# A change to a kernel

A Trainium2 kernel in Tile for eight cores. Each change is traced through the code before it is run; then its result is given, and at the end why.

## The inputs

From the reference program:

~~~python
D_MODEL = 2048
BATCH = 1
SEQ = 128
DEPTH = 1
DEC_BATCH = 1
DEC_SEQ = 512
PAST_LEN = 256
GRID_W = 64
HEAD_DIM = 128
ATTN_WIDTH = D_MODEL // 2
NA_HEADS = ATTN_WIDTH // HEAD_DIM
POOL_WIDTH = D_MODEL - ATTN_WIDTH
POOL_GROUPS = 4
POOL_GROUP_WIDTH = POOL_WIDTH // POOL_GROUPS
POOL_WINDOWS = (2, 4, 8, 16)
MIX_WIDTH = ATTN_WIDTH + POOL_WIDTH
IN_WIDTH = 3 * ATTN_WIDTH + POOL_WIDTH
WIN_R_MAX = 8
WIN_C = 16
STRIP_C = 2 * WIN_C
Q_BLOCK = 128
D_FF = ((8 * D_MODEL + 3 * 256 - 1) // (3 * 256)) * 256
EPS = 1e-6
NEG = -1e30
kernel_name = "hybrid_natten_poolmix_flow_step"
_drawn_inputs = setup_float32
def setup_float32(seed: int = 0) -> dict:
    key = jax.random.key(0)
    ks = jax.random.split(key, 24)
    f32 = jnp.float32
    def nrm(k, shape, scale):
        return jax.random.normal(k, shape, f32) * scale
    def gain(k, shape):
        return 1.0 + 0.05 * jax.random.normal(k, shape, f32)
    return {
        "x_prompt": nrm(ks[0], (BATCH, SEQ, D_MODEL), 1.0),
        "x_sample": nrm(ks[1], (DEC_BATCH, DEC_SEQ, D_MODEL), 1.0),
        "cache_k": nrm(ks[2], (DEC_BATCH, DEPTH, PAST_LEN, NA_HEADS, HEAD_DIM), 1.0),
        "cache_v": nrm(ks[3], (DEC_BATCH, DEPTH, PAST_LEN, NA_HEADS, HEAD_DIM), 1.0),
        "c": nrm(ks[4], (DEC_BATCH, D_MODEL), 1.0),
        "c_ctx": nrm(ks[5], (D_MODEL,), 1.0),
        "w_ada": nrm(ks[6], (DEPTH, D_MODEL, 6 * D_MODEL), 0.5 * D_MODEL ** -0.5),
        "b_ada": nrm(ks[7], (DEPTH, 6 * D_MODEL), 0.02),
        "norm1_g": gain(ks[8], (DEPTH, D_MODEL)),
        "w_in": nrm(ks[9], (DEPTH, D_MODEL, IN_WIDTH), D_MODEL ** -0.5),
        "q_norm_g": gain(ks[10], (DEPTH, HEAD_DIM)),
        "k_norm_g": gain(ks[11], (DEPTH, HEAD_DIM)),
        "rpb": nrm(ks[12], (DEPTH, NA_HEADS, 2 * WIN_R_MAX - 1, 2 * WIN_C - 1), 0.1),
        "w_pool": nrm(ks[13], (DEPTH, POOL_GROUPS, POOL_GROUP_WIDTH, POOL_GROUP_WIDTH), POOL_GROUP_WIDTH ** -0.5),
        "pool_scale": gain(ks[14], (DEPTH, POOL_WIDTH)),
        "out_norm_attn_g": gain(ks[15], (DEPTH, ATTN_WIDTH)),
        "out_norm_pool_g": gain(ks[16], (DEPTH, POOL_WIDTH)),
        "w_out": nrm(ks[17], (DEPTH, MIX_WIDTH, D_MODEL), MIX_WIDTH ** -0.5),
        "norm2_g": gain(ks[18], (DEPTH, D_MODEL)),
        "w_gate": nrm(ks[19], (DEPTH, D_MODEL, D_FF), D_MODEL ** -0.5),
        "w_up": nrm(ks[20], (DEPTH, D_MODEL, D_FF), D_MODEL ** -0.5),
        "w_down": nrm(ks[21], (DEPTH, D_FF, D_MODEL), D_FF ** -0.5),
    }
def setup_float32(seed=0):
    import zlib
    import numpy as np
    out = dict(_drawn_inputs(seed))
    spreads = {}
    factors = {'q_norm_g': 7.568,
     'rpb': 7.637,
     'pool_scale': 5.6,
     'out_norm_attn_g': 5.533,
     'out_norm_pool_g': 5.673,
     'norm2_g': 4.224}
    for name, (base, spread) in spreads.items():
        noise = np.random.default_rng([zlib.crc32(name.encode()), seed]).standard_normal(out[name].shape)
        drawn = base * np.exp(spread * noise) if base else spread * noise
        out[name] = __import__('jax').numpy.asarray(drawn.astype(out[name].dtype))
    for name, factor in factors.items():
        out[name] = (out[name] * factor).astype(out[name].dtype)
    return out
def setup_inputs():
    return {k: jnp.asarray(v).astype(jnp.bfloat16) for k, v in setup_float32(0).items()}
~~~

## The kernel

This version passes the check below.

~~~python
import numpy as np
import ml_dtypes
import concourse.bass as bass
import concourse.tile as tile
from concourse import mybir
BF = mybir.dt.bfloat16
F32 = mybir.dt.float32
AF = mybir.ActivationFunctionType
OP = mybir.AluOpType
AX = mybir.AxisListType
GROUPS = [list(range(8))]
EIGHT = ("core_a", "core_b", "hbm")
K = 1024
EPS = 1e-6
P2 = 48 * K
PH = 69 * K
P3 = 90 * K
P4 = 122 * K
P5 = 147 * K
KEYT = {0: [0, 1], 1: [0, 1, 2], 2: [1, 2, 3], 3: [2, 3]}
CHUNKS = ([4, 0, 1], [2, 3])
def input_shard_spec():
    return {
        "cache_k": (None, None, None, EIGHT, None),
        "cache_v": (None, None, None, EIGHT, None),
        "rpb": (None, EIGHT, None, None),
        "w_pool": (None, ("core_a", "core_b"), None, "hbm"),
        "pool_scale": (None, EIGHT),
        "out_norm_attn_g": (None, EIGHT),
        "out_norm_pool_g": (None, EIGHT),
        "w_out": (None, None, EIGHT),
        "norm2_g": (None, EIGHT),
        "w_gate": (None, None, EIGHT),
        "w_up": (None, None, EIGHT),
        "w_down": (None, None, EIGHT),
    }
def _bf(a):
    return np.ascontiguousarray(a).astype(ml_dtypes.bfloat16)
def _raw_pos():
    cb, r, c = np.meshgrid(np.arange(4), np.arange(8), np.arange(16), indexing="ij")
    return (r * 64 + cb * 16 + c).reshape(-1)
def _band(length, w):
    t = np.arange(length)
    lo = np.clip(t - w // 2, 0, length)
    hi = np.clip(t + w // 2, 0, length)
    m = np.zeros((length, length), np.float64)
    for i in range(length):
        m[lo[i]:hi[i], i] = 1.0 / (hi[i] - lo[i])
    return m - np.eye(length)
def _band_table():
    raw = _raw_pos()
    rows = []
    for core in range(8):
        w = (2, 4, 8, 16)[core // 2]
        s = _band(512, w)[np.ix_(raw, raw)].reshape(4, 128, 512)
        p = _band(128, w)
        rows.append(np.concatenate([s[0], s[1], s[2], s[3], p], axis=1))
    return _bf(np.stack(rows))
def _mask_tables():
    onehot = np.zeros((16, 128), np.float32)
    for q in range(128):
        onehot[q % 16, q] = 1.0
    mask = []
    for qb in range(4):
        for kt in KEYT[qb]:
            qc = qb * 16 + np.arange(16)[:, None]
            kc = kt * 16 + np.arange(16)[None, :]
            qs = np.clip(qc - 8, 0, 48)
            mask.append(np.where((kc >= qs) & (kc < qs + 16), 0.0, -1e30))
    return _bf(np.concatenate([onehot] + mask, axis=1))
def kernel(tc: tile.TileContext, ins: dict, outs: list) -> None:
    nc = tc.nc
    V, S, G, PE, SP = nc.vector, nc.scalar, nc.gpsimd, nc.tensor, nc.sync
    cc_np = np.zeros((128, 800), np.float32)
    cc_np[:, 0:128] = np.eye(128)
    cc_np[:, 128:256] = np.eye(128)[::-1]
    cc_np[0:16, 256:544] = _mask_tables().astype(np.float32)
    consts_np = _bf(cc_np)
    consts_np[:, 544:800] = np.ascontiguousarray(np.eye(128, dtype=np.float32)).view(ml_dtypes.bfloat16)
    consts = nc.inline_tensor(consts_np, name="c_all")
    band_c = nc.inline_tensor(_band_table(), name="c_band")
    zero_c = nc.inline_tensor(_bf(np.zeros((1, 512))), name="c_zero")
    rpb_pad = nc.dram_tensor("rpb_pad", [1, 512], BF)
    with (
        tc.sbuf_pool(name="arena", bufs=1) as ar,
        tc.sbuf_pool(name="keep", bufs=1) as kp,
        tc.psum_pool(name="psum", bufs=1) as pp,
    ):
        def at(off, shape, dt, name, bufs=1):
            return ar.tile(shape, dt, name=name, tag=name, offset=off, bufs=bufs)
        def small(shape, dt, name, bufs=1):
            return kp.tile(shape, dt, name=name, tag=name, bufs=bufs)
        def ps_big():
            return pp.tile([128, 1024], F32, name="ps_s", tag="s", bufs=2)
        def ps_po():
            return pp.tile([128, 512], F32, name="ps_po", tag="po", bufs=1)
        def ps_fill():
            return pp.tile([128, 512], F32, name="ps_fill", tag="fill", bufs=2)
        def ps_tp(shape=(128, 1024), dt=BF):
            return pp.tile(list(shape), dt, name="ps_tp", tag="tp", bufs=1)
        def gather(dst, src, stream):
            dst, src = dst.bitcast(F32), src.bitcast(F32)
            with tc.collective(replica_groups=GROUPS, shared_outs=[dst], sems=1, stream=stream) as cc:
                inc = cc.remote_dma_broadcast_einops(
                    dst, src, remote_sem=cc.sems[0], repeat="R p f -> S p R f")
                cc.wait_inc(cc.sems[0], inc, acquire=[dst])
                return cc.last_trigger
        S.preload_act_table_set("natural_log_exp_and_others")
        vecA = small([48, 128], BF, "vecA")
        S.dma_start(vecA[0:16, :], ins["c"][:].rearrange("o (k p) -> (o k) p", p=128))
        S.dma_start(vecA[16:32, :], ins["c_ctx"][:].rearrange("(k p) -> k p", p=128))
        cst = small([128, 800], BF, "cst")
        G.dma_start(cst[:], consts[:])
        ident = cst[:, 0:128]
        jrev = cst[:, 128:256]
        mk = cst[0:16, 256:544]
        identf = cst[:, 544:800].bitcast(F32)
        G.dma_start(vecA[32:48, :], ins["norm1_g"][:].rearrange("o (k p) -> (o k) p", p=128))
        pid = nc.partition_id()
        x80 = at(P4, [80, 2048], BF, "x80")
        SP.dma_start(x80[0:64, :], ins["x_sample"][0][bass.ds(pid * 64, 64), :])
        SP.dma_start(x80[64:80, :], ins["x_prompt"][0][bass.ds(pid * 16, 16), :])
        eps = small([128, 1], F32, "eps")
        V.memset(eps[:], EPS)
        onesf = small([128, 128], F32, "onesf")
        V.memset(onesf[:], 1.0)
        ones1 = small([128, 1], BF, "ones1")
        V.memset(ones1[:], 1.0)
        wada = ins["w_ada"][:].rearrange("o (k p) n -> (o p) k n", p=128)
        ada = {}
        def load_ada(j, parts=2):
            t = at(P3, [128, 16, 256], BF, "ada", bufs=4)
            ada[j] = t
            step = 16 // parts
            for h in range(parts):
                SP.dma_start(
                    t[:, h * step:(h + 1) * step, :],
                    wada[:, h * step:(h + 1) * step, bass.ds(pid * 256 + j * 2048, 256)],
                )
        load_ada(1)
        load_ada(0)
        rp = rpb_pad[:]
        G.dma_start(rp, zero_c[:])
        vecB = small([12, 128], BF, "vecB")
        vecC = small([7, 128], BF, "vecC")
        G.dma_start(
            vecB[0:12, :],
            ins["b_ada"][:].rearrange("o (j r t p) -> (o j) r t p", j=6, r=8, t=2)[:, bass.ds(pid, 1), :, :],
        )
        G.dma_start(vecC[0:2, :], ins["norm2_g"][:].rearrange("o (t p) -> (o t) p", p=128))
        for i, n in enumerate(["out_norm_attn_g", "pool_scale", "out_norm_pool_g", "q_norm_g", "k_norm_g"]):
            G.dma_start(vecC[2 + i:3 + i, :], ins[n][:])
        winu = ins["w_in"][:].rearrange("o (k p) n -> (o p) k n", p=128)
        w_qkv = at(P2, [128, 16, 384], BF, "w_qkv")
        w_u = at(P2 + 12 * K, [128, 16, 256], BF, "w_u")
        winq = ins["w_in"][:].rearrange("o (k p) (j n) -> (o p) k j n", p=128, j=4)
        def load_qkv(a, b):
            for j in range(3):
                SP.dma_start(w_qkv[:, a:b, j * 128:(j + 1) * 128],
                             winq[:, a:b, j, bass.ds(pid * 128, 128)])
        def gate(ap, src, eng=None):
            s3 = src.unsqueeze(2).to_broadcast(list(ap.shape)) if len(ap.shape) == 3 else src
            (V if eng is None else eng).tensor_copy(ap, s3)
        load_qkv(0, 2)
        SP.dma_start(rp[:, 16:16 + 465], ins["rpb"][:].rearrange("o h a b -> (o h) (a b)"))
        ptA = ps_tp((128, 48))
        PE.transpose(ptA[:, 0:32], vecA[0:32, :], cst[0:32, 0:32])
        cT = small([128, 48], F32, "cT")
        V.tensor_copy(cT[:, 0:32], ptA[:, 0:32])
        ce = small([128, 32], F32, "ce")
        V.tensor_scalar(ce[:], cT[:, 0:32], -80.0, None, OP.max)
        S.activation(ce[:], ce[:], AF.Exp, scale=-1.0)
        V.tensor_scalar(ce[:], ce[:], 1.0, None, OP.add)
        V.reciprocal(ce[:], ce[:])
        sc = small([128, 16, 2], BF, "sc")
        V.tensor_tensor(
            sc[:].rearrange("p k c -> p c k"),
            ce[:].rearrange("p (c k) -> p c k", c=2),
            cT[:, 0:32].rearrange("p (c k) -> p c k", c=2),
            OP.mult,
        )
        xn = at(P4 + 4 * K, [80, 2048], BF, "xn")
        r1 = small([80, 1], F32, "r1")
        S.activation(xn[:], x80[:], AF.Square, accum_out=r1[:])
        S.activation(r1[:], r1[:], AF.Ln, scale=1.0 / 2048, bias=eps[0:80, 0:1])
        S.activation(r1[:], r1[:], AF.Exp, scale=-0.5)
        V.tensor_scalar(xn[:], x80[:], r1[:, 0:1], None, OP.mult)
        payA = at(P4 + 10 * K + 768, [128, 16, 48], BF, "payA")
        payB = at(P4 + 9 * K + 512, [128, 514], BF, "payB")
        payBv = payB[:, 0:512].rearrange("p (k f) -> p k f", f=32)
        for half in range(2):
            tp = ps_tp() if half == 0 else pp.tile([128, 1024], BF, name="ps_fb", tag="fill", bufs=2)
            for kk in range(8):
                k = half * 8 + kk
                PE.transpose(tp[:, kk * 80:(kk + 1) * 80], xn[:, k * 128:(k + 1) * 128], cst[0:80, 0:80])
            tv = tp[:, 0:640].rearrange("p (k f) -> p k f", f=80)
            ks = slice(half * 8, half * 8 + 8)
            V.tensor_copy(payA[:, ks, 0:32], tv[:, :, 0:32])
            S.activation(payA[:, ks, 32:48], tv[:, :, 64:80], AF.Copy)
            V.tensor_copy(payBv[:, ks, :], tv[:, :, 32:64])
        hA = at(P4 + 12 * K + 512, [128, 8, 768], BF, "hA")
        hB = at(P4, [128, 8, 514], BF, "hB")
        hM = at(PH, [128, 16, 640], BF, "hM")
        gather(hA[:], payA[:].rearrange("p k f -> p (k f)"), "xA")
        ptB = ps_tp((128, 64))
        PE.transpose(ptB[:, 0:12], vecB[:], cst[0:12, 0:12])
        PE.transpose(ptB[:, 16:64], vecA[:], cst[0:48, 0:48])
        vb = small([128, 19], F32, "vb")
        V.tensor_copy(vb[:, 0:12], ptB[:, 0:12])
        V.tensor_copy(cT[:, 32:48], ptB[:, 48:64])
        adaS = small([128, 6, 2, 2], F32, "adaS")
        def ada_mm(*js):
            ps = ps_fill()
            for j in js:
                for t in range(2):
                    for k in range(16):
                        PE.matmul(ps[:, 4 * j + 2 * t:4 * j + 2 * t + 2], lhsT=ada[j][:, k, t * 128:(t + 1) * 128],
                                  rhs=sc[:, k, :], start=k == 0, stop=k == 15)
            a, n = min(js), len(js)
            V.tensor_tensor(
                adaS[:, a:a + n, :, :].rearrange("p j t c -> p (j t) c"),
                ps[:, 4 * a:4 * (a + n)].rearrange("p (q c) -> p q c", c=2),
                vb[:, 2 * a:2 * (a + n)].unsqueeze(2).to_broadcast([128, 2 * n, 2]), OP.add)
        ada_mm(1, 0)
        ev1 = small([128, 8, 8], F32, "ev1")
        gather(ev1[:], adaS[:, 0:2, :, :].rearrange("p j t c -> p (j t c)"), "e1")
        wt = small([128, 128], BF, "wt")
        V.tensor_scalar(wt[:], ident, adaS[:, 0, 0, 0:1], None, OP.mult)
        warm = ps_po()
        for i in range(10):
            PE.matmul(warm[:], lhsT=wt[:], rhs=cst[:, 0:512], start=True, stop=True)
        ptC = ps_tp((128, 8))
        PE.transpose(ptC[:, 0:7], vecC[:], cst[0:7, 0:7])
        V.tensor_copy(vb[:, 12:19], ptC[:, 0:7])
        qs = small([128, 1], F32, "qs")
        V.scalar_tensor_tensor(qs[:], vb[:, 17:18], 128.0 ** -0.5, vb[:, 18:19], OP.mult, OP.mult)
        psop = small([128, 1], F32, "psop")
        V.tensor_tensor(psop[:], vb[:, 15:16], vb[:, 16:17], OP.mult)
        s1 = small([128, 2, 16], F32, "s1")
        for c in range(2):
            V.scalar_tensor_tensor(
                s1[:, c, :].rearrange("p (r t) -> p r t", t=2),
                ev1[:, :, 4 + c:8:2], 1.0,
                cT[:, 32:48].rearrange("p (r t) -> p r t", t=2), OP.add, OP.mult)
        gate(w_qkv[0:1, 2:16, 0:384:128], adaS[0:1, 0, 0, 0:1])
        for (a, b) in ((2, 4), (4, 8), (8, 12), (12, 16)):
            load_qkv(a, b)
        hA4 = hA[:].rearrange("p r (k f) -> p r k f", f=48)
        hB4 = hB[:, :, 0:512].rearrange("p r (k f) -> p r k f", f=32)
        last = {}
        def after(inst, prior):
            tc.add_manual_dep(inst.ins, prior.ins.name, mybir.DependencyInfo(
                mybir.DependencyClass.NoSync, mybir.DependencyReason.DATA), reason="engine order")
        def modulate(dst, src, k, cnd, eng):
            scl = s1[:, cnd, k:k + 1]
            sft = ev1[:, k // 2, (k % 2) * 2 + cnd:(k % 2) * 2 + cnd + 1]
            if eng is V:
                last["V"] = V.tensor_scalar(dst, src, scl, sft, OP.mult, OP.add)
            else:
                last["S"] = S.activation(dst, src, AF.Identity, scale=scl, bias=sft)
        def modulate_pair(src4, k, t0, eng):
            modulate(hM[:, k, t0 * 128:t0 * 128 + 256].rearrange("p (b r c) -> p b r c", b=2, c=16),
                     src4[:, :, k, 0:32].rearrange("p r (b c) -> p b r c", b=2), k, 0, eng)
        def hview(t, k):
            return hM[:, k, t * 128:(t + 1) * 128]
        qT = at(P5 + 20 * K, [128, 5, 128], BF, "qT")
        kT = at(P5 + 20 * K + 1280, [128, 5, 128], BF, "kT")
        vt = at(P5 + 20 * K + 2560, [128, 5, 128], BF, "vt")
        pay_p = small([128, 650], BF, "pay_p")
        pay_kv = small([128, 258], BF, "pay_kv")
        def qkv_post(t, ps):
            junk = small([128, 128], BF, "junk", bufs=2)
            st = small([128, 2], F32, "st", bufs=2)
            i0 = S.activation(junk[:], ps[:, 0:128], AF.Square, accum_out=st[:, 0:1])
            after(i0, last["S"])
            S.activation(junk[:], ps[:, 128:256], AF.Square, accum_out=st[:, 1:2])
            S.activation(st[:], st[:], AF.Ln, scale=1.0 / 128, bias=eps[:, 0:1])
            S.activation(st[:], st[:], AF.Exp, scale=-0.5)
            qk = at(P5 + 24 * K, [128, 256], BF, "qk", bufs=2)
            i1 = V.tensor_scalar(qk[:, 0:128], ps[:, 0:128], st[:, 0:1], None, OP.mult)
            after(i1, last["V"])
            V.tensor_scalar(qk[:, 128:256], ps[:, 128:256], st[:, 1:2], None, OP.mult)
            S.activation(vt[:, t, :], ps[:, 256:384], AF.Copy)
            tp = ps_tp()
            PE.transpose(tp[:, 0:128], qk[:, 0:128], ident)
            PE.transpose(tp[:, 128:256], qk[:, 128:256], ident)
            V.tensor_copy(qT[:, t, :], tp[:, 0:128])
            V.tensor_scalar(kT[:, t, :], tp[:, 128:256], qs[:, 0:1], None, OP.mult)
            if t == 4:
                V.tensor_tensor(pay_kv[:, 0:128], qk[:, 128:256], kgb[:], OP.mult)
                V.tensor_copy(pay_kv[:, 128:256], vt[:, 4, :])
        pqs = ps_big()
        pq = {4: pqs[:, 0:512], 0: pqs[:, 512:1024], 1: ps_po()}
        for k in range(16):
            modulate(hM[:, k, 512:640].rearrange("p (r c) -> p r c", c=16), hA4[:, :, k, 32:48], k, 1, S)
            modulate_pair(hA4, k, 0, V)
            if k == 14:
                V.tensor_copy(payB[:, 512:514], hM[:, 14, 0:2])
                gather(hB[:], payB[:], "xB")
            for t in (4, 0, 1):
                PE.matmul(pq[t][:, 0:384], lhsT=hview(t, k), rhs=w_qkv[:, k, :], start=k == 0, stop=k == 15)
        for k in range(16):
            modulate_pair(hB4, k, 2, V if k % 3 < 2 else S)
        chunk = at(P5 + 27 * K, [128, 265], BF, "chunk")
        kgb = small([128, 128], BF, "kgb")
        kg_ap = ins["k_norm_g"][:]
        gate(w_u[0:1, 0:16:8, 0:1], hM[0:1, 15, 0:1])
        for h in range(2):
            SP.dma_start(
                w_u[:, 8 * h:8 * h + 8, :],
                winu[:, 8 * h:8 * h + 8, bass.ds((pid // 2) * 256 + 3072, 256)],
            )
        gate(kgb[0:1, 0:1], adaS[0:1, 0, 0, 0:1])
        SP.dma_start(kgb[:], bass.AP(kg_ap.tensor, 0, [[0, 128], [1, 128]]))
        ck = at(P5 + 28 * K, [128, 2, 128], BF, "ck")
        gate(ck[0:1, 0, 0:1], adaS[0:1, 0, 0, 0:1])
        SP.dma_start(ck[:], ins["cache_k"][:].rearrange("a b (t p) h d -> (a b p) t (h d)", p=128))
        cv = at(P5 + 28 * K + 512, [128, 2, 128], BF, "cv")
        gate(cv[0:1, 0, 0:1], adaS[0:1, 0, 0, 0:1])
        SP.dma_start(cv[:], ins["cache_v"][:].rearrange("a b (t p) h d -> (a b p) t (h d)", p=128))
        SP.dma_start(chunk[:], bass.AP(rp.tensor, 0, [[31, 8], [1, 16], [1, 265]]))
        load_ada(2)
        load_ada(4)
        band = at(P5 + 8 * K, [128, 2176], BF, "band")
        SP.dma_start(band[:], band_c[:][bass.ds(pid, 1), :, :].rearrange("o p f -> (o p) f"))
        wp = small([128, 2, 128], BF, "wp")
        gate(wp[0:1, 0, 0:1], adaS[0:1, 0, 0, 0:1])
        SP.dma_start(wp[:], ins["w_pool"][:].rearrange("a b (t p) e -> (a b p) t e", p=128))
        w_out = at(P5, [128, 16, 256], BF, "w_out")
        gate(w_out[0:1, 0, 0:1], hM[0:1, 15, 0:1])
        SP.dma_start(w_out[:], ins["w_out"][:].rearrange("o (k p) n -> (o p) k n", p=128))
        load_ada(3)
        xs = small([128, 5, 256], BF, "xs")
        xs_view = ins["x_sample"][0].rearrange("(r c) d -> r c d", c=64)
        for t in (4, 0, 1, 2, 3):
            if t == 4:
                SP.dma_start(xs[:, t, :], ins["x_prompt"][0][:, bass.ds(pid * 256, 256)])
            else:
                SP.dma_start(xs[:, t, :], xs_view[:, t * 16:(t + 1) * 16, bass.ds(pid * 256, 256)])
        pq2 = {2: ps_fill(), 3: ps_fill()}
        for t in (4, 0, 1):
            qkv_post(t, pq[t])
        ckT = at(P5 + 29 * K, [128, 256], BF, "ckT")
        tpc = ps_tp()
        for i in range(2):
            PE.transpose(tpc[:, i * 128:(i + 1) * 128], ck[:, i, :], ident)
        V.tensor_scalar(ckT[:], tpc[:, 0:256], vb[:, 17:18], 128.0 ** -0.5, OP.mult, OP.mult)
        for k in range(16):
            for t in (2, 3):
                PE.matmul(pq2[t][:, 0:384], lhsT=hview(t, k), rhs=w_qkv[:, k, :], start=k == 0, stop=k == 15)
        for t in (2, 3):
            qkv_post(t, pq2[t])
        wg = at(0, [128, 16, 704], BF, "wg")
        wu = at(22 * K, [128, 16, 704], BF, "wu")
        gsrc = ins["w_gate"][:].rearrange("o (k p) n -> (o p) k n", p=128)
        usrc = ins["w_up"][:].rearrange("o (k p) n -> (o p) k n", p=128)
        def load_gu(a, b, src=None):
            for (w, d) in ((wg, gsrc), (wu, usrc)):
                if src is not None:
                    gate(w[0:1, 0, a:a + 1], src)
                SP.dma_start(w[:, :, a:b], d[:, :, a:b])
        pay_a = [small([128, 390], BF, "pay_a0"), small([128, 260], BF, "pay_a1")]
        moff = {}
        o = 128
        for qb in range(4):
            moff[qb] = o
            o += 16 * len(KEYT[qb])
        def attention(t):
            ps = ps_big()
            if t == 4:
                nloc, n = 128, 128
                PE.matmul(ps[:, 0:128], lhsT=qT[:, 4, :], rhs=kT[:, 4, :], start=True, stop=True)
            else:
                kts = KEYT[t]
                nk = len(kts)
                nloc = nk * 128
                n = nloc + 256
                PE.matmul(ps[:, 0:nloc], lhsT=qT[:, t, :],
                          rhs=kT[:, kts[0]:kts[0] + nk, :], start=True, stop=False)
                b0 = 16 + (kts[0] - t) * 16
                c3 = chunk[:]
                bias_ap = bass.AP(c3.tensor, c3.offset + b0, [list(c3.ap[0]), [16, nk], [31, 8], [1, 16]])
                PE.matmul(ps[:, 0:nloc], lhsT=jrev, rhs=bias_ap, start=False, stop=False)
                m3 = mk
                mask_ap = bass.AP(m3.tensor, m3.offset + moff[t], [list(m3.ap[0]), [16, nk], [0, 8], [1, 16]])
                PE.matmul(ps[:, 0:nloc], lhsT=mk[:, 0:128], rhs=mask_ap, start=False, stop=True)
                if nk == 2:
                    PE.matmul(ps[:, nloc:nloc + 256], lhsT=qT[:, t, :], rhs=ckT[:], start=True, stop=True)
                else:
                    for i in range(2):
                        PE.matmul(ps[:, nloc + i * 128:nloc + (i + 1) * 128], lhsT=qT[:, t, :],
                                  rhs=ckT[:, i * 128:(i + 1) * 128], start=True, stop=True)
            nm = small([128, 2], F32, "nm", bufs=2)
            V.tensor_reduce(nm[:, 0:1], ps[:, 0:n], AX.X, OP.max, negate=True)
            p = at(P5 + 15 * K, [128, 640], BF, "p", bufs=2)
            S.activation(p[:, 0:n], ps[:, 0:n], AF.Exp, bias=nm[:, 0:1], accum_out=nm[:, 1:2])
            V.reciprocal(nm[:, 1:2], nm[:, 1:2])
            V.tensor_scalar(p[:, 0:n], p[:, 0:n], nm[:, 1:2], None, OP.mult)
            tp = ps_tp()
            nt = n // 128
            for i in range(nt):
                PE.transpose(tp[:, i * 128:(i + 1) * 128], p[:, i * 128:(i + 1) * 128], ident)
            pT = at(P5 + 17 * K + 512, [128, 640], BF, "pT", bufs=2)
            V.tensor_copy(pT[:, 0:n], tp[:, 0:n])
            po = ps_po()
            for i in range(nt):
                if i * 128 < nloc:
                    vv = vt[:, 4 if t == 4 else KEYT[t][i], :]
                else:
                    vv = cv[:, i - nloc // 128, :]
                PE.matmul(po[:, 0:128], lhsT=vv, rhs=pT[:, i * 128:(i + 1) * 128], start=i == 0, stop=i == nt - 1)
            ch = 0 if t in CHUNKS[0] else 1
            i = CHUNKS[ch].index(t)
            pay = pay_a[ch]
            S.activation(pay[:, i * 128:(i + 1) * 128], po[:, 0:128], AF.Copy, scale=vb[:, 14:15])
            sq = small([128, 128], BF, "sq", bufs=2)
            S.activation(sq[:], po[:, 0:128], AF.Square)
            pst = po[:, 256:512]
            PE.matmul(pst[:, 0:1], lhsT=sq[:], rhs=ones1[:], start=True, stop=True)
            so = len(CHUNKS[ch]) * 128 + 2 * i
            V.tensor_copy(pay[:, so:so + 2].bitcast(F32), pst[:, 0:1])
        eva = [at(P4 + 14 * K + 512, [128, 8, 390], BF, "eva0"), at(P4 + 20 * K + 768, [128, 8, 260], BF, "eva1")]
        evp = at(P4, [128, 8, 650], BF, "evp")
        for t in CHUNKS[0]:
            attention(t)
        gather(eva[0][:], pay_a[0][:], "e2a")
        load_gu(0, 256, pay_a[0][0:1, 388:390].bitcast(F32))
        ut = at(P5 + 12 * K + 512, [128, 5, 256], BF, "ut")
        def u_tile(t):
            ps = ps_fill()
            for k in range(16):
                PE.matmul(ps[:, 0:256], lhsT=hview(t, k), rhs=w_u[:, k, :], start=k == 0, stop=k == 15)
            S.activation(ut[:, t, :], ps[:, 0:256], AF.Copy)
        u_tile(4)
        u_tile(0)
        attention(2)
        u_tile(1)
        attention(3)
        gather(eva[1][:], pay_a[1][:], "e2b")
        u_tile(2)
        u_tile(3)
        dT = at(PH, [128, 2, 640], BF, "dT")
        for c in range(2):
            ps = ps_fill()
            for t in range(4):
                PE.matmul(ps[:, 0:512], lhsT=ut[:, t, c * 128:(c + 1) * 128],
                          rhs=band[:, t * 512:(t + 1) * 512], start=t == 0, stop=t == 3)
            if c == 0:
                S.activation(dT[:, c, 0:512], ps[:, 0:512], AF.Copy)
            else:
                V.tensor_copy(dT[:, c, 0:512], ps[:, 0:512])
        ps = ps_fill()
        for c in range(2):
            PE.matmul(ps[:, c * 128:(c + 1) * 128], lhsT=ut[:, 4, c * 128:(c + 1) * 128], rhs=band[:, 2048:2176],
                      start=True, stop=True)
        S.activation(dT[:, :, 512:640], ps[:, 0:256].rearrange("p (c f) -> p c f", c=2), AF.Copy)
        sqp = at(P5 + 25 * K, [128, 640], BF, "sqp")
        for (a, b) in ((0, 512), (512, 640)):
            ps = ps_fill()
            for c in range(2):
                PE.matmul(ps[:, 0:b - a], lhsT=wp[:, c, :], rhs=dT[:, c, a:b], start=c == 0, stop=c == 1)
            S.activation(sqp[:, a:b], ps[:, 0:b - a], AF.Square, scale=vb[:, 15:16])
            V.tensor_scalar(pay_p[:, a:b], ps[:, 0:b - a], psop[:, 0:1], None, OP.mult)
        pst = ps_fill()
        for t in range(5):
            PE.matmul(pst[:, t:t + 1], lhsT=sqp[:, t * 128:(t + 1) * 128], rhs=ones1[:], start=True, stop=True)
        V.tensor_copy(pay_p[:, 640:650].bitcast(F32), pst[:, 0:5])
        gather(evp[:], pay_p[:], "e2p")
        load_gu(256, 512, pay_p[0:1, 640:642].bitcast(F32))
        ada_mm(2, 4, 3)
        rowg = small([128, 2, 2, 256], F32, "rowg")
        def row_bcast(gi, j):
            ps = ps_fill()
            for c in range(2):
                for t in range(2):
                    dg = small([128, 128], F32, "dg", bufs=3)
                    V.tensor_scalar(dg[:], identf[:], adaS[:, j, t, c:c + 1], None, OP.mult)
                    PE.matmul(ps[:, (c * 2 + t) * 128:(c * 2 + t + 1) * 128], lhsT=onesf[:], rhs=dg[:],
                              start=True, stop=True)
            S.activation(rowg[:, gi, :, :], ps[:, 0:512].rearrange("p (c f) -> p c f", c=2), AF.Copy)
        row_bcast(0, 2)
        def warm_pe(lhsT, n):
            w = ps_po()
            for i in range(n):
                PE.matmul(w[:], lhsT=lhsT, rhs=cst[:, 0:512], start=True, stop=True)
        s2 = small([128, 2, 2], F32, "s2")
        for t in range(2):
            V.tensor_scalar(s2[:, t, :], adaS[:, 4, t, :], 1.0, vb[:, 12 + t:13 + t], OP.add, OP.mult)
        x1 = small([128, 5, 256], F32, "x1")
        pay3 = {t: small([128, 260], BF, "pay3_%d" % t) for t in (4, 0, 1, 2, 3)}
        ev3 = [at(P2, [128, 3, 8, 260], BF, "ev3a"), at(P2 + 12 * K + 512, [128, 2, 8, 260], BF, "ev3b")]
        for t in (1, 2, 3):
            V.memset(pay3[t][:, 128:258:129], 0.0)
        for t, cnd in ((4, 1), (0, 0)):
            V.tensor_copy(pay3[t][:, 128:258:129], adaS[:, 3, :, cnd])
        rP = small([128, 5], F32, "rP")
        V.tensor_reduce(rP[:], evp[:, :, 640:650].bitcast(F32).rearrange("p r t -> p t r"), AX.X, OP.add)
        S.activation(rP[:], rP[:], AF.Ln, scale=1.0 / 1024, bias=eps[:, 0:1])
        S.activation(rP[:], rP[:], AF.Exp, scale=-0.5)
        wA, wP = ps_big(), ps_big()
        pattn = {4: wA[:, 0:256], 0: wA[:, 256:512], 1: wA[:, 512:768]}
        ppool = {4: wP[:, 0:256], 0: wP[:, 512:768]}
        def attn_half(ch):
            toks = CHUNKS[ch]
            nt = len(toks)
            rA = small([128, 3], F32, "rA", bufs=2)
            V.tensor_reduce(
                rA[:, 0:nt], eva[ch][:, :, nt * 128:nt * 130].bitcast(F32).rearrange("p r t -> p t r"),
                AX.X, OP.add)
            S.activation(rA[:, 0:nt], rA[:, 0:nt], AF.Ln, scale=1.0 / 1024, bias=eps[:, 0:1])
            S.activation(rA[:, 0:nt], rA[:, 0:nt], AF.Exp, scale=-0.5)
            if ch == 1:
                f = ps_fill()
                pattn[2], pattn[3] = f[:, 0:256], f[:, 256:512]
            for i, t in enumerate(toks):
                for r in range(8):
                    PE.matmul(pattn[t], lhsT=eva[ch][:, r, i * 128:(i + 1) * 128], rhs=w_out[:, r, :],
                              start=r == 0, stop=r == 7)
            for i, t in enumerate(toks):
                cnd = 1 if t == 4 else 0
                ta = small([128, 256], F32, "ta", bufs=2)
                V.scalar_tensor_tensor(ta[:], pattn[t], rA[:, i:i + 1], rowg[:, 0, cnd, :], OP.mult, OP.mult)
                V.tensor_tensor(x1[:, t, :], ta[:], xs[:, t, :], OP.add)
        def pool_half(ch):
            if ch == 0:
                ppool[1] = ps_fill()[:, 0:256]
            else:
                f = ps_big()
                ppool[2], ppool[3] = f[:, 0:256], f[:, 512:768]
            for i, t in enumerate(CHUNKS[ch]):
                cnd = 1 if t == 4 else 0
                for r in range(8):
                    PE.matmul(ppool[t], lhsT=evp[:, r, t * 128:(t + 1) * 128], rhs=w_out[:, 8 + r, :],
                              start=r == 0, stop=r == 7)
                tb = at(P4 + 10 * K + 512, [128, 256], F32, "tb", bufs=2)
                V.scalar_tensor_tensor(tb[:], ppool[t], rP[:, t:t + 1], rowg[:, 0, cnd, :], OP.mult, OP.mult)
                x1b = small([128, 256], BF, "x1b", bufs=2)
                V.tensor_tensor(x1b[:], tb[:], x1[:, t, :], OP.add)
                tp = ps_tp()
                for dt_ in range(2):
                    PE.transpose(tp[:, dt_ * 128:(dt_ + 1) * 128], x1b[:, dt_ * 128:(dt_ + 1) * 128], ident)
                junk2 = small([128, 256], BF, "junk2", bufs=2)
                S.activation(junk2[:], x1b[:], AF.Square, accum_out=pay3[t][:, 258:260].bitcast(F32))
                S.activation(pay3[t][:, 0:128], tp[:, 0:128], AF.Copy, scale=s2[:, 0, cnd:cnd + 1])
                V.tensor_scalar(pay3[t][:, 129:257], tp[:, 128:256], s2[:, 1, cnd:cnd + 1], None, OP.mult)
                V.tensor_tensor(x1[:, t, :], tb[:], x1[:, t, :], OP.add)
                gather(ev3[ch][:, i], pay3[t][:], "e3%d" % t)
        attn_half(0)
        pool_half(0)
        warm_pe(pay3[1][:, 0:128], 8)
        load_gu(512, 704, pay3[1][0:1, 258:260].bitcast(F32))
        attn_half(1)
        pool_half(1)
        ev_kv = at(P4 + 20 * K, [128, 8, 258], BF, "ev_kv")
        V.tensor_copy(pay_kv[:, 256:258], pay3[3][:, 0:2])
        gather(ev_kv[:], pay_kv[:], "ekv")
        SP.dma_start(outs[2][0, 0].rearrange("t h d -> t (h d)"), ev_kv[:, :, 0:128])
        SP.dma_start(outs[3][0, 0].rearrange("t h d -> t (h d)"), ev_kv[:, :, 128:256])
        ada5 = at(P4, [128, 16, 256], BF, "ada5")
        ada[5] = ada5
        gate(ada5[0:1, 0, 0:1], pay3[3][0:1, 258:260].bitcast(F32))
        SP.dma_start(ada5[:], wada[:, :, bass.ds(pid * 256 + 5 * 2048, 256)])
        wd = at(P3, [128, 8, 6, 256], BF, "wd")
        dsrc = ins["w_down"][:].rearrange("o (r f) n -> (o r) f n", r=8)
        gate(wd[0:1, :, 0:6:5, 0:1].rearrange("p r t n -> p r (t n)"), pay3[3][0:1, 258:260].bitcast(F32))
        for r in range(8):
            SP.dma_start(wd[:, r, 0:5, :], dsrc[r, 0:640, :].rearrange("(t p) n -> p t n", p=128))
        SP.dma_start(wd[0:64, :, 5, :], dsrc[:, 640:704, :].rearrange("r p n -> p r n"))
        aw = [at(P5 + 19 * K, [128, 6, 384], BF, "awA"), at(P5 + 24 * K, [128, 6, 256], BF, "awB")]
        arv = [
            [at(PH, [128, 8, 3, 384], BF, "arA0"), at(P5, [128, 8, 3, 384], BF, "arA1")],
            [at(P4, [128, 8, 3, 256], BF, "arB0"), at(P4 + 12 * K + 256, [128, 8, 3, 256], BF, "arB1")],
        ]
        bgu = small([128, 6, 2, 2], F32, "bgu")
        FT = ([0, 1, 2], [3, 4, 5])
        for ch, toks in enumerate(CHUNKS):
            nt = len(toks)
            n = nt * 128
            w1 = 129 if ch == 0 else 128
            W = nt * w1
            V.memset(aw[ch][64:128, 5, :], 0.0)
            r2 = small([128, 3], F32, "r2", bufs=2)
            red = V.tensor_reduce(
                r2[:, 0:nt], ev3[ch][:, :, :, 258:260].bitcast(F32).rearrange("p i r o -> p i (r o)"),
                AX.X, OP.add)
            if ch == 1:
                tc.add_manual_dep(red.ins, mark.ins.name, mybir.DependencyInfo(
                    mybir.DependencyClass.NoSync, mybir.DependencyReason.DATA), reason="engine order")
            S.activation(r2[:, 0:nt], r2[:, 0:nt], AF.Ln, scale=1.0 / 2048, bias=eps[:, 0:1])
            S.activation(r2[:, 0:nt], r2[:, 0:nt], AF.Exp, scale=-0.5)
            rb = None
            for grp in range(2):
                for slot, ft in enumerate(FT[grp]):
                    ps = ps_big()
                    m = 64 if ft == 5 else 128
                    if ft == 5:
                        if ch == 0:
                            wh = at(44 * K, [128, 16, 128], BF, "wh")
                            after(V.tensor_copy(wh[:, :, 0:64], wg[:, :, 640:704]), mark0[0])
                            after(S.activation(wh[:, :, 64:128], wu[:, :, 640:704], AF.Copy), mark0[1])
                        for k in range(16):
                            PE.matmul(ps[:, 0:W], lhsT=wh[:, k, :],
                                      rhs=ev3[ch][:, :, k // 2, (k % 2) * 129:(k % 2) * 129 + w1],
                                      start=k == 0, stop=k == 15)
                        gp, up = ps[0:64, 0:512], ps[64:128, 0:512]
                    else:
                        for (wt, o2) in ((wg, 0), (wu, 512)):
                            for k in range(16):
                                PE.matmul(ps[:, o2:o2 + W], lhsT=wt[:, k, ft * 128:(ft + 1) * 128],
                                          rhs=ev3[ch][:, :, k // 2, (k % 2) * 129:(k % 2) * 129 + w1],
                                          start=k == 0, stop=k == 15)
                        gp, up = ps[:, 0:512], ps[:, 512:1024]
                    if rb is None:
                        pr = ps_po()
                        for i in range(nt):
                            dg = small([128, 128], F32, "dg", bufs=3)
                            V.tensor_scalar(dg[:], identf[:], r2[:, i:i + 1], None, OP.mult)
                            PE.matmul(pr[:, i * 128:(i + 1) * 128], lhsT=onesf[:], rhs=dg[:], start=True, stop=True)
                        rb = at(P5 + 27 * K, [128, 384], F32, "rb", bufs=2)
                        S.activation(rb[:, 0:n], pr[:, 0:n], AF.Copy)
                    rbu = rb[64:128, :] if ft == 5 else rb
                    if ch == 0:
                        V.tensor_copy(bgu[0:m, ft, 0, :], gp[:, 128:258:129])
                        V.tensor_copy(bgu[0:m, ft, 1, :], up[:, 128:258:129])
                    g1 = at(P3 + 24 * K, [128, 384], F32, "g1", bufs=2)
                    u1 = at(P3 + 27 * K, [128, 384], F32, "u1", bufs=2)
                    sg = at(P3 + 30 * K, [128, 384], BF, "sg", bufs=2)
                    for (d1, src, rr) in ((g1, gp, rb[0:m, 0:n]), (u1, up, rbu[:, 0:n])):
                        V.tensor_tensor(d1[0:m, 0:n].rearrange("p (i f) -> p i f", i=nt),
                                        src[:, 0:W].rearrange("p (i f) -> p i f", i=nt)[:, :, 0:128],
                                        rr.rearrange("p (i f) -> p i f", i=nt), OP.mult)
                    spans = ((0, 128, 0), (128, 384, 1)) if ch == 0 else ((0, 256, 1),)
                    for (a, b, cnd) in spans:
                        sa = S.activation(sg[0:m, a:b], g1[0:m, a:b], AF.Silu, bias=bgu[0:m, ft, 0, cnd:cnd + 1])
                        stt = V.scalar_tensor_tensor(
                            aw[ch][0:m, ft, a:b],
                            u1[0:m, a:b], bgu[0:m, ft, 1, cnd:cnd + 1], sg[0:m, a:b], OP.add, OP.mult)
                    if ch == 0 and ft == 4:
                        mark = stt
                    if ch == 0 and ft == 2:
                        mark0 = (stt, sa)
                dst = arv[ch][grp]
                if ch == 0 and grp == 1:
                    ada_mm(5)
                    row_bcast(1, 5)
                gather(dst[:].rearrange("p r t f -> p r (t f)"),
                       aw[ch][:, 3 * grp:3 * grp + 3, :].rearrange("p t f -> p (t f)"), "e4%d%d" % (ch, grp))
        nt_last = len(CHUNKS[1]) - 1
        ys_view = outs[1][0].rearrange("(r c) d -> r c d", c=64)
        for ch, toks in enumerate(CHUNKS):
            for i, t in enumerate(toks):
                cnd = 1 if t == 4 else 0
                last = ch == 1 and i == nt_last
                halves = ((0, 128), (128, 256)) if last else ((0, 256),)
                if not last:
                    fo = small([128, 256], BF, "fo", bufs=2)
                    fin = at((ch * 3 + i) * 4 * K, [128, 8, 256], BF, "fin%d" % t)
                if t == 4:
                    dst3 = outs[0][0].rearrange("t (r f) -> t r f", r=8)
                else:
                    dst3 = ys_view[:, t * 16:(t + 1) * 16, :].rearrange("r c (q f) -> r c q f", q=8)
                for hi, (a, b) in enumerate(halves):
                    pd = ps_po() if (i + hi) % 2 == 0 else ps_fill()
                    j = 0
                    for grp in range(2):
                        for slot, ft in enumerate(FT[grp]):
                            m = 64 if ft == 5 else 128
                            for r in range(8):
                                PE.matmul(pd[:, 0:b - a], lhsT=arv[ch][grp][0:m, r, slot, i * 128:(i + 1) * 128],
                                          rhs=wd[0:m, r, ft, a:b], start=j == 0, stop=j == 47)
                                j += 1
                    ty = small([128, 256], F32, "ta", bufs=2)
                    V.tensor_tensor(ty[:, a:b], pd[:, 0:b - a], rowg[:, 1, cnd, a:b], OP.mult)
                    if last:
                        foh = small([128, 128], BF, "fo%d" % hi)
                        finh = at((ch * 3 + i) * 4 * K + hi * 2 * K, [128, 8, 128], BF, "fin%d%d" % (t, hi))
                    else:
                        foh, finh = fo, fin
                    V.tensor_tensor(foh[:], ty[:, a:b], x1[:, t, a:b], OP.add)
                    gather(finh[:], foh[:], "e5%d%d" % (t, hi))
                    if t == 4:
                        SP.dma_start(dst3, finh[:])
                    else:
                        SP.dma_start(dst3[:, :, :, a:b], finh[:])
~~~

## The check

Each version is built for the chip and then run in the instruction-level simulator with its race detector on. The run must end, and the outputs must be finite and agree with the reference within bounds. A version can fail by a data race, a semaphore race, a deadlock, NaN or inf, wrong values, a read of memory that it has not written, or a refusal by the build. The simulator fills memory that was never written with NaN and refuses most reads of bytes that still belong to an earlier tile. Tile gives a tile its slot at its first write; tiles of one tag take their slots in the order in which the code first writes them, while other ready work may be reordered; a deadlock over slots is found when the kernel is built.

## Change 1, to the kernel above

~~~diff
--- before.py
+++ after.py
@@ -357,7 +357,7 @@
         def load_gu(a, b, src=None):
             for (w, d) in ((wg, gsrc), (wu, usrc)):
                 if src is not None:
-                    gate(w[0:1, 0, a:a + 1], src)
+                    gate(w[0:1, 0, a:a + src.shape[-1]], src)
                 SP.dma_start(w[:, :, a:b], d[:, :, a:b])
         pay_a = [small([128, 390], BF, "pay_a0"), small([128, 260], BF, "pay_a1")]
         moff = {}
@@ -425,6 +425,20 @@
             attention(t)
         gather(eva[0][:], pay_a[0][:], "e2a")
         load_gu(0, 256, pay_a[0][0:1, 388:390].bitcast(F32))
+        rowg = small([128, 2, 2, 256], F32, "rowg")
+        def row_bcast(gi, j):
+            ps = ps_fill()
+            for c in range(2):
+                for t in range(2):
+                    dg = small([128, 128], F32, "dg", bufs=3)
+                    V.tensor_scalar(dg[:], identf[:], adaS[:, j, t, c:c + 1], None, OP.mult)
+                    PE.matmul(ps[:, (c * 2 + t) * 128:(c * 2 + t + 1) * 128], lhsT=onesf[:], rhs=dg[:],
+                              start=True, stop=True)
+            S.activation(rowg[:, gi, :, :], ps[:, 0:512].rearrange("p (c f) -> p c f", c=2), AF.Copy)
+        def warm_pe(lhsT, n):
+            w = ps_po()
+            for i in range(n):
+                PE.matmul(w[:], lhsT=lhsT, rhs=cst[:, 0:512], start=True, stop=True)
         ut = at(P5 + 12 * K + 512, [128, 5, 256], BF, "ut")
         def u_tile(t):
             ps = ps_fill()
@@ -439,6 +453,8 @@
         gather(eva[1][:], pay_a[1][:], "e2b")
         u_tile(2)
         u_tile(3)
+        ada_mm(2)
+        row_bcast(0, 2)
         dT = at(PH, [128, 2, 640], BF, "dT")
         for c in range(2):
             ps = ps_fill()
@@ -467,36 +483,9 @@
         V.tensor_copy(pay_p[:, 640:650].bitcast(F32), pst[:, 0:5])
         gather(evp[:], pay_p[:], "e2p")
         load_gu(256, 512, pay_p[0:1, 640:642].bitcast(F32))
-        ada_mm(2, 4, 3)
-        rowg = small([128, 2, 2, 256], F32, "rowg")
-        def row_bcast(gi, j):
-            ps = ps_fill()
-            for c in range(2):
-                for t in range(2):
-                    dg = small([128, 128], F32, "dg", bufs=3)
-                    V.tensor_scalar(dg[:], identf[:], adaS[:, j, t, c:c + 1], None, OP.mult)
-                    PE.matmul(ps[:, (c * 2 + t) * 128:(c * 2 + t + 1) * 128], lhsT=onesf[:], rhs=dg[:],
-                              start=True, stop=True)
-            S.activation(rowg[:, gi, :, :], ps[:, 0:512].rearrange("p (c f) -> p c f", c=2), AF.Copy)
-        row_bcast(0, 2)
-        def warm_pe(lhsT, n):
-            w = ps_po()
-            for i in range(n):
-                PE.matmul(w[:], lhsT=lhsT, rhs=cst[:, 0:512], start=True, stop=True)
-        s2 = small([128, 2, 2], F32, "s2")
-        for t in range(2):
-            V.tensor_scalar(s2[:, t, :], adaS[:, 4, t, :], 1.0, vb[:, 12 + t:13 + t], OP.add, OP.mult)
         x1 = small([128, 5, 256], F32, "x1")
         pay3 = {t: small([128, 260], BF, "pay3_%d" % t) for t in (4, 0, 1, 2, 3)}
         ev3 = [at(P2, [128, 3, 8, 260], BF, "ev3a"), at(P2 + 12 * K + 512, [128, 2, 8, 260], BF, "ev3b")]
-        for t in (1, 2, 3):
-            V.memset(pay3[t][:, 128:258:129], 0.0)
-        for t, cnd in ((4, 1), (0, 0)):
-            V.tensor_copy(pay3[t][:, 128:258:129], adaS[:, 3, :, cnd])
-        rP = small([128, 5], F32, "rP")
-        V.tensor_reduce(rP[:], evp[:, :, 640:650].bitcast(F32).rearrange("p r t -> p t r"), AX.X, OP.add)
-        S.activation(rP[:], rP[:], AF.Ln, scale=1.0 / 1024, bias=eps[:, 0:1])
-        S.activation(rP[:], rP[:], AF.Exp, scale=-0.5)
         wA, wP = ps_big(), ps_big()
         pattn = {4: wA[:, 0:256], 0: wA[:, 256:512], 1: wA[:, 512:768]}
         ppool = {4: wP[:, 0:256], 0: wP[:, 512:768]}
@@ -546,9 +535,22 @@
                 V.tensor_tensor(x1[:, t, :], tb[:], x1[:, t, :], OP.add)
                 gather(ev3[ch][:, i], pay3[t][:], "e3%d" % t)
         attn_half(0)
+        ada_mm(4, 3)
+        s2 = small([128, 2, 2], F32, "s2")
+        for t in range(2):
+            V.tensor_scalar(s2[:, t, :], adaS[:, 4, t, :], 1.0, vb[:, 12 + t:13 + t], OP.add, OP.mult)
+        for t in (1, 2, 3):
+            V.memset(pay3[t][:, 128:258:129], 0.0)
+        for t, cnd in ((4, 1), (0, 0)):
+            V.tensor_copy(pay3[t][:, 128:258:129], adaS[:, 3, :, cnd])
+        warm_pe(pay3[4][:, 128:256], 6)
+        rP = small([128, 5], F32, "rP")
+        V.tensor_reduce(rP[:], evp[:, :, 640:650].bitcast(F32).rearrange("p r t -> p t r"), AX.X, OP.add)
+        S.activation(rP[:], rP[:], AF.Ln, scale=1.0 / 1024, bias=eps[:, 0:1])
+        S.activation(rP[:], rP[:], AF.Exp, scale=-0.5)
         pool_half(0)
         warm_pe(pay3[1][:, 0:128], 8)
-        load_gu(512, 704, pay3[1][0:1, 258:260].bitcast(F32))
+        load_gu(512, 704, pay3[1][0:1, 127:130])
         attn_half(1)
         pool_half(1)
         ev_kv = at(P4 + 20 * K, [128, 8, 258], BF, "ev_kv")
~~~

### Trace

1. The diff, hunk by hunk.
 - `load_gu`: the gate width goes from 1 to `src.shape[-1]`.
 - `rowg`, `row_bcast` and `warm_pe` are defined earlier, after the first `load_gu`; tags `rowg`, `dg`, `fill`, `po`.
 - `ada_mm(2)` and `row_bcast(0, 2)` run after `u_tile(3)`.
 - The block with `ada_mm(2, 4, 3)`, `s2`, the `pay3` writes at columns 128 and 257, and `rP` is removed after "e2p".
 - After `attn_half(0)`: `ada_mm(4, 3)`, `s2`, the same `pay3` writes, a new `warm_pe(pay3[4][:, 128:256], 6)`, then `rP`.
 - The last `load_gu` is gated on `pay3[1][0:1, 127:130]`, three BF columns.

2. Gate width. For the calls with `388:390` and `640:642` bitcast to F32, two BF elements become one, so the width is 1 as before. For the last call, source and destination are both [1, 3]: `w[0:1, 0, 512:515]`. With a two-dimensional destination `gate` passes the source straight to `tensor_copy`. The destination lies inside 512:704, which the DMA then overwrites. Who wrote columns 127, 128 and 129 of `pay3[1]`? Column 127 comes from `S.activation(pay3[t][:, 0:128], ...)`, column 128 from the memset, column 129 from `V.tensor_scalar(pay3[t][:, 129:257], ...)`, all before the call. Legal and written.

3. `ada_mm(2)`. `a, n = 2, 1`: PSUM columns 8:12, `adaS[:, 2:3]`, `vb[:, 4:6]`, with four columns broadcast as 2 by 2. The weights `ada[2]` were loaded long before. `ada_mm(4, 3)`: `min` is 3, n is 2, columns 12:20, all written by j = 3 (12:16) and j = 4 (16:20). Each `start` clears the bank's bits, but every sixteen-step group is finished before the next begins, so no partial sum is lost.

4. Slots of `ada`. The five loads are 1, 0, 2, 4, 3 over four slots. `ada[3]` takes the slot of `ada[1]`, released by `ada_mm(1, 0)`, long past. Does holding `ada[4]` and `ada[3]` longer block anything? `wd` at P3 is first written after `pool_half(1)`, which follows. No cycle arises.

5. `row_bcast(0, 2)` reads `adaS[:, 2]`, written by the line just before, and `identf` and `onesf`, written at the start. It writes `rowg[:, 0]`, which `attn_half` first reads later. It takes one `fill` tile and frees it through the ACT copy; `dT` takes `fill` next. That closes on the evacuating line.

6. Moved reads. `s2` is first read in `pool_half(0)`; `rP` likewise; both are now written just before it. `attn_half(0)` reads `eva[0]`, `w_out`, `rowg`, `rA` and `xs`, none of which moved behind it. `evp` is still received by "e2p" earlier, and `rP` reads it before `ada5` claims P4.

7. `warm_pe(pay3[4][:, 128:256], 6)`. The stationary operand is 128 columns, 128 to 255. Which of them hold data at that point? The tile `small([128, 260], BF, "pay3_4")` has its own tag with bufs 1. The only writer so far is `V.tensor_copy(pay3[t][:, 128:258:129], adaS[:, 3, :, cnd])`. A step of 129 from 128 below 258 gives the two columns 128 and 257. Inside the operand only column 128 is written.

8. Could an earlier line have filled columns 129 to 255? The writers of `pay3[4]` are the copy above and, inside `pool_half(0)`, the activation into 0:128, the `tensor_scalar` into 129:257 and the accumulator into 258:260. All three of the latter come after the `warm_pe` call in the code; the later `tensor_scalar` must wait on this read rather than feed it. 127 of 128 stationary columns are never-written bytes.

9. Does it matter, since the `po` result is not consumed? The matmul still reads the operand, six times; the check fails such a read of memory the kernel has not written, and that memory is filled with NaN. The other warm call, `warm_pe(pay3[1][:, 0:128], 8)`, comes after `pool_half(0)` and reads columns fully written by the activation, so it is in a different position.

10. `po` slot: `warm_pe` takes the single `po` buffer after the attention tiles are drained and the next use waits on it. No hang.

11. Weighing. Gates, slots and moved producers close. The one fault is the unwritten stationary operand, present on every schedule because its writer follows it in the code. The NaN stays in a PSUM tile that no line reads, so an output NaN is not expected; the forecast is that the run stops on the read of `pay3[4]` columns 129 to 255.

Verdict before the run: it reads memory that it has not written, or goes out of bounds (chance of passing: 4 in 100).

### Result

The version read memory that it had not written, or went out of bounds.

~~~text
concourse.bass_interp.WorkerFailure: Worker process crashed during simulation: 1 (exit code 1), 2 (exit code 1), 3 (exit code 1), 4 (exit code 1), 7 (exit code 1), 8 (exit code 1)
Worker 1 raised RuntimeError: Attempt to read data for sbuf tensor pay3_4_919 (id: 103) accessed memory that's partially uninitialized
(The other workers' errors are in this exception's `raised`, and on stderr.)
~~~

## Trying a fix

Steps 7 and 8 found this fault. `pay3_4` in the message is the tile `pay3[4]`; "partially uninitialized" fits 128:256 with only column 128 written. A zero fill before the copy supplies 129 to 255 and keeps the operand of `warm_pe` and its timing.

~~~diff
--- before.py
+++ after.py
@@ -542,4 +542,5 @@
         for t in (1, 2, 3):
             V.memset(pay3[t][:, 128:258:129], 0.0)
+        V.memset(pay3[4][:, 128:258], 0.0)
         for t, cnd in ((4, 1), (0, 0)):
             V.tensor_copy(pay3[t][:, 128:258:129], adaS[:, 3, :, cnd])
~~~

The fill covers all 128 stationary columns, and the copy then restores the shift values in 128 and 257. The later `tensor_scalar` into 129:257 waits for the warm matmuls' read, and the gather sends its result. No space or slot is added. The remaining risk is a fault in the moved `ada_mm`, `rowg` or `rP` lines that the first stop hid; none shows in the code. Chance of passing: 92 in 100.

The patched version passed the check.

The run confirms that with `V.memset(pay3[4][:, 128:258], 0.0)` in place the read is accepted and the moved lines hide no second fault in the simulator; the patched version was not run on a chip. The patch cures the fault by writing the operand's bytes; since nothing reads the warm product, and the copy and the later `tensor_scalar` overwrite all the filled columns before the gather, it changes no output. It keeps every part of the change and adds one small VectorE fill ahead of the warm matmuls, so the try's words that it keeps their timing are not borne out by the run.

## Why change 1 failed

The deciding rule comes from the check: a plain matmul's read of never-written memory fails, whether or not anything uses the product. Before the change the only warm-up on a `pay3` tile was `warm_pe(pay3[1][:, 0:128], 8)`, which follows the activation that fills its whole operand.

By the code, a chip's outputs would not suffer: the product lands in a `po` tile that nothing reads, and the tile's next user starts with `start=True`, which the Trainium skill's PSUM page says overwrites. Only the checker objects.

The trace in hindsight. The trace's forecast was right. Steps 7 and 8 decided it, and their counts hold on recount.

Step 2 holds: the last gate is three columns wide, and 127, 128 and 129 each have an earlier writer. Step 3's ranges also hold: 8:12, then 12:20. Its "four columns broadcast as 2 by 2" is inexact: the four PSUM columns are only viewed as 2 by 2, and what is broadcast is the two columns `vb[:, 4:6]`. Step 10, "takes the single `po` buffer after the attention tiles are drained", holds, since all five `attention` calls precede it.

The patched version keeps the widened gate, the moved `ada_mm` and `row_bcast` calls and the moved `rP`, so its pass settles those doubts in the simulator.

To carry over. When a read, such as a warm-up or dummy matmul, is added on a tile that is filled piecemeal, list the writers before it in code order and check that together they cover every column of the operand, strided writes included, even if nobody reads the result.
